# A change to a kernel

A Trainium2 kernel in raw Bass. Each change is traced through the code before it is run; then its result is given, and at the end why.

## The inputs

From the reference program:

~~~python
D_MODEL = 2048
BATCH = 1
SEQ = 256
DEPTH = 1
CTX_LEN = 256
GRID_W = 64
N_BRANCH = 4
BRANCH_W = D_MODEL // N_BRANCH
GROUP_W = 128
N_GROUPS = BRANCH_W // GROUP_W
N_IN_SLICES = 8
IN_W = N_IN_SLICES * BRANCH_W
POOL_WINDOWS = (2, 4, 8, 16)
CHUNK = 128
CONV_W = 4
LRU_C = 8.0
NA_HEADS = N_GROUPS
NA_HEAD_DIM = GROUP_W
NA_WIN_R = 8
NA_WIN_C = 16
D_FF = -(-(8 * D_MODEL) // (3 * 256)) * 256
EPS = 1e-6
NEG_INF = -1e30
kernel_name = "hybrid_pool_sgu_rglru_natten_gated_merge"
_drawn_inputs = setup_inputs
def setup_inputs(seed: int = 0) -> dict:
    key = jax.random.key(seed)
    ks = jax.random.split(key, 32)
    f32 = jnp.float32
    D = D_MODEL
    def nrm(k, shape, std):
        return jax.random.normal(k, shape, f32) * std
    a_c = jax.random.uniform(ks[21], (DEPTH, 2, BRANCH_W), f32, 0.9, 0.999)
    a_base = a_c ** (1.0 / LRU_C)
    return {
        "x": nrm(ks[0], (BATCH, SEQ, D), 1.0),
        "c": nrm(ks[1], (BATCH, D), 1.0),
        "ctx": nrm(ks[2], (BATCH, CTX_LEN, D), 1.0),
        "c_ctx": nrm(ks[3], (D,), 1.0),
        "w_mod": nrm(ks[4], (DEPTH, D, 6 * D), 0.5 * D ** -0.5),
        "b_mod": nrm(ks[5], (DEPTH, 6 * D), 0.02),
        "g_mix": 1.0 + nrm(ks[6], (DEPTH, D), 0.02),
        "g_ffn": 1.0 + nrm(ks[7], (DEPTH, D), 0.02),
        "g_final": 1.0 + nrm(ks[8], (D,), 0.02),
        "w_in": nrm(ks[9], (DEPTH, D, IN_W), D ** -0.5),
        "w_pool": nrm(ks[10], (DEPTH, N_GROUPS, GROUP_W, GROUP_W), GROUP_W ** -0.5),
        "pool_scale": 1.0 + nrm(ks[11], (DEPTH, BRANCH_W), 0.1),
        "gmlp_ln_g": 1.0 + nrm(ks[12], (DEPTH, BRANCH_W), 0.02),
        "w_sp": nrm(ks[13], (DEPTH, N_GROUPS, CHUNK, CHUNK), CHUNK ** -0.5),
        "b_sp": 1.0 + nrm(ks[14], (DEPTH, N_GROUPS, CHUNK), 0.1),
        "conv_w": nrm(ks[15], (DEPTH, CONV_W, BRANCH_W), CONV_W ** -0.5),
        "conv_b": nrm(ks[16], (DEPTH, BRANCH_W), 0.02),
        "w_rg": nrm(ks[17], (DEPTH, 2, N_GROUPS, GROUP_W, GROUP_W), GROUP_W ** -0.5),
        "b_rg": nrm(ks[18], (DEPTH, 2, BRANCH_W), 0.1),
        "w_ig": nrm(ks[19], (DEPTH, 2, N_GROUPS, GROUP_W, GROUP_W), GROUP_W ** -0.5),
        "b_ig": nrm(ks[20], (DEPTH, 2, BRANCH_W), 0.1),
        "lru_lam": jnp.log(a_base) - jnp.log1p(-a_base),
        "rpb": nrm(ks[22], (DEPTH, NA_HEADS, 2 * NA_WIN_R - 1, 2 * NA_WIN_C - 1), 0.1),
        "w_branch": nrm(ks[23], (DEPTH, N_BRANCH, BRANCH_W, D), BRANCH_W ** -0.5),
        "w_gate": nrm(ks[24], (DEPTH, D, N_BRANCH, D), D ** -0.5),
        "w_out": nrm(ks[25], (DEPTH, D, D), D ** -0.5),
        "w_ffn_gate": nrm(ks[26], (DEPTH, D, D_FF), D ** -0.5),
        "w_ffn_up": nrm(ks[27], (DEPTH, D, D_FF), D ** -0.5),
        "w_ffn_down": nrm(ks[28], (DEPTH, D_FF, D), D_FF ** -0.5),
    }
def setup_inputs(seed=0):
    import zlib
    import numpy as np
    out = dict(_drawn_inputs(seed))
    spreads = {}
    factors = {'g_mix': 5.79,
     'g_ffn': 33.597,
     'g_final': 23.021,
     'pool_scale': 14.576,
     'gmlp_ln_g': 67.16,
     'b_sp': 14.015,
     'b_rg': 23.971,
     'b_ig': 20.673,
     'rpb': 200.0,
     'conv_b': 10.387}
    for name, (base, spread) in spreads.items():
        noise = np.random.default_rng([zlib.crc32(name.encode()), seed]).standard_normal(out[name].shape)
        drawn = base * np.exp(spread * noise) if base else spread * noise
        out[name] = __import__('jax').numpy.asarray(drawn.astype(out[name].dtype))
    for name, factor in factors.items():
        out[name] = (out[name] * factor).astype(out[name].dtype)
    return out
~~~

## The kernel

This version passes the check below. Parts that the changes do not touch are left out, as marked.

~~~python
from contextlib import ExitStack
import numpy as np
import concourse.bass as bass
from concourse import mybir
F32 = mybir.dt.float32
F32R = mybir.dt.float32r
ALU = mybir.AluOpType
ACT = mybir.ActivationFunctionType
AX_X = mybir.AxisListType.X
P = 128
D = 2048
T = 256
KT = D // P
BW = 512
G4 = BW // P
# ... lines 16 to 20 left out
GRID = 64
# ... lines 22 to 28 left out
EPS = 1e-6
MASKED = -1e30
NDR = 7
PITCH = 128
# ... lines 33 to 58 left out
CST_MASK, CST_N = 128, 192
# ... lines 60 to 62 left out
MOD2_0, EARLY, MOD_TILES = 24, 2, 3 * KT
MOD_AT = [[t for t in range(MOD_TILES) if 4 + t * 32 // MOD_TILES == w] for w in range(BLK)]
# ... lines 65 to 70 stand in the diff
    def did(self, ins):
        ins.then_inc(self.sem, 1)
        self.n += 1
        return ins
    def wait(self, back=0):
        n = self.n - back
        self.eng.wait_ge(self.sem, n if self.i is None else n + self.i * self.per)
    def enter(self, i, first, per):
# ... lines 79 to 84 left out
def build(nc, x, c, ctx, c_ctx, w_mod, b_mod, g_mix, g_ffn, g_final, w_in, w_pool, pool_scale,
# ... lines 86 to 88 left out
    with ctxs:
        def sb(name, shape, dt=F32):
            return ctxs.enter_context(nc.sbuf_tensor(name, shape, dt))
# ... lines 92 to 94 left out
        HI = sb("HI", [P, RING, PC], F32R)
        LO = sb("LO", [P, RING, PC], F32R)
# ... lines 97 to 104 stand in the diff
        PA = sb("PA", [P, P])
        PB = sb("PB", [P, PB_N])
        MC1 = sb("MC1", [P, 2 * KT, 2])
        A1 = sb("A1", [P, KT, 2])
        MC2 = sb("MC2", [P, 4 * KT])
        A2 = sb("A2", [P, KT])
        EPSC = sb("EPSC", [P, 1])
        ST = sb("ST", [P, 64])
        LRC = sb("LRC", [P, 8, 8])
        MR = sb("MR", [P, 2, BW])
# ... lines 115 to 120 left out
        KTT = ATT[:, 0:2048].rearrange("p (h t) -> p h t", h=G4)
        VAL = ATT[:, 2048:4096].rearrange("p (s n) -> p s n", s=4)
        QT = ATT[:, 4096:5120].rearrange("p (h t) -> p h t", h=G4)
        TB = ATT[:, 5120:6656].rearrange("p (h j n) -> p h j n", h=G4, j=6)
        PT = ATT[:, 6656:8704].rearrange("p (h j t) -> p h j t", h=2, j=4)
        S4 = ATT[:, 0:4096].rearrange("p (n e) -> p n e", n=NB)
        MG = ATT[:, 4096:8192].rearrange("p (f e) -> p f e", f=4)
        LT = ATT[:, 4096:8192].rearrange("p (u a e) -> p u a e", u=2, a=4)
        ACC = ATT[:, 0:4096].rearrange("p (n e) -> p n e", n=4)
# ... lines 130 to 135 stand in the diff
        SHP = BR[:, 8704:9216].rearrange("p (k n) -> p k n", k=KT)
        RAWX = BR[:, 9216:12288].rearrange("p (s e) -> p s e", s=3)
        CROW = BR[0:2 * KT, 8192:8320]
        SCP = BR[:, 12288:12800].rearrange("p (k n) -> p k n", k=KT)
        PICK = BR[:, 12800:12804]
        KEYS_SUM = BR[:, 4096:6144]
        VALUES_SUM = BR[:, 6144:8192]
        LP = BR[:, 0:2080].rearrange("p (g s w) -> p g s w", g=G4, s=2)
        LG = BR[:, 2080:3104]
        RC = BR[:, 2080:3104].rearrange("p (g t) -> p g t", g=G4)
        U = BR[:, 3104:4128].rearrange("p (g t) -> p g t", g=G4)
        V = BR[:, 4128:5152].rearrange("p (s n) -> p s n", s=2)
        ZP = BR[:, 5152:6240].rearrange("p (g w) -> p g w", g=G4)
        Z = BR[:, 6240:7264].rearrange("p (b e) -> p b e", b=2)
        YF = BR[:, 7264:8288].rearrange("p (g t) -> p g t", g=G4)
        PR = BR[:, 6240:8288].rearrange("p (u e) -> p u e", u=4)
        SW = BR[:, 8288:11360].rearrange("p (m n) -> p m n", m=24)
# ... lines 153 to 159 stand in the diff
        ACCG = BR[:, 4096:6144].rearrange("p (m n) -> p m n", m=4)
        MR4 = BR[:, 8192:10240].rearrange("p (s e) -> p s e", s=4)
        ACCB = BR[:, 10368:11904].rearrange("p (s e) -> p s e", s=3)
        JUNK = ATT[:, 8192:8704]
        TMP = ATT[:, 7168:8192].rearrange("p (s n) -> p s n", s=2)
        DG = ATT[:, 7168:7424].rearrange("p (s n) -> p s n", s=2)
# ... lines 166 to 172 stand in the diff
            b, w = 4 + u // 2 % 2 * 2, P if u < 8 else T
# ... lines 174 to 178 left out
        def mod_raw(p):
            slots = [RAWX[:, j, :] for j in range(3)] + [MR.rearrange("p s e -> p (s e)"), ACCM.rearrange("p s e -> p (s e)")]
            slots += [BR[:, j * PC:(j + 1) * PC] for j in range(4)]
# ... lines 182 to 184 left out
        toeplitz = nc.dram_tensor("toeplitz_rows", [NB * NDR * GRID * PITCH], F32, kind="Internal").ap()
# ... lines 186 to 189 left out
        used = sem("piece_used")
        own_a, own_v = sem("act_own"), sem("dve_own")
        S = {}
        def s(name):
            if name not in S:
                S[name] = sem(name)
            return S[name]
# ... lines 197 to 205 left out
        def _(sp):
            def mod_piece(ch, j):
                p, col = 8 * ch + j, (1 - j % 2) * D + ch * CW
                if p >= MOD_RING:
                    sp.wait_ge(s("mod1_used"), p - MOD_RING + 1)
                elif p >= 5:
                    sp.wait_ge(s("x_turned"), 4 * ((p - 5) // 2 + 1))
                sp.dma_start(mod_raw(p).rearrange("p (t n) -> p t n", n=CW), v_mod[:, j // 2, :, col:col + CW])\
                    .then_inc(mod1_landed[p % MOD_RING], 16)
            def input_piece(p):
                kind, q = INPUTS[p]
                if p >= RING:
                    sp.wait_ge(lo_done, p + 1)
# ... lines 219 to 221 left out
            def piece(p, j, view, q, col):
                sp.wait_ge(lo_done, p + 1)
# ... lines 224 to 226 left out
            for k in range(4):
                sp.dma_start(XTOK[:, k, :], tokens[k]).then_inc(s(f"tokens{k}"), 16)
# ... lines 229 to 257 left out
            with sp.Fori(1, FC - 1) as m:
# ... lines 259 to 261 left out
                for j in range(8):
                    sp.wait_ge(lo_done, base + 8 + j + 1)
# ... lines 264 to 275 left out
            for t in range(2):
                for n in (1, 0, 2, 3):
                    if n:
# ... lines 279 to 287 stand in the diff
                    (PAROW, PA_GMIX, g_mix[0].rearrange("(a n) -> a n", n=P)),
# ... lines 289 to 295 left out
]
            for dst, r0, src in rows:
                n = src.shape[0]
                pool.dma_start(dst[r0:r0 + n, :], src).then_inc(s("rows_in"), 16)
# ... lines 300 to 309 left out
            for half in range(2):
                for h in range(NB):
                    src = bass.AP(toeplitz.tensor, (h * NDR + 1 - half) * GRID * PITCH + GRID - 1,
                                  [[PITCH - 1, GRID], [GRID * PITCH, 6], [1, GRID]])
                    pool.dma_start(TB[half * GRID:(half + 1) * GRID, h, :, :], src).then_inc(s("tb_in"), 16)
            for i, (m0, src) in enumerate(((0, w_pool[0]), (4, w_sp[0]), (8, w_rg[0].rearrange("a g p n -> (a g) p n")),
                                           (16, w_ig[0].rearrange("a g p n -> (a g) p n")))):
                n = src.shape[0]
                pool.dma_start(SW[:, m0:m0 + n, :], src.rearrange("m p n -> p m n")).then_inc(s("small_in"), 16)
            pool.dma_start(LNG, gmlp_ln_g.to_broadcast([P, BW])).then_inc(s("small_in"), 16)
            pool.dma_start(BSP, b_sp.rearrange("a g n -> a (g n)").to_broadcast([P, BW])).then_inc(s("small_in"), 16)
            pool.dma_start(RC.rearrange("p g t -> p (g t)"), rc.rearrange("(a n) -> a n", a=1).to_broadcast([P, 4 * T]))\
                .then_inc(s("small_in"), 16)
            def mod_group(g, slots, ring, landed, first):
                for k in range(KT):
                    pool.wait_ge(s("mod_used"), g * KT + (k + 3 - ring))
# ... lines 326 to 333 left out
            pool.wait_ge(s("branches_made"), 1)
# ... lines 335 to 349 left out
        def _(act):
            own = Own(act, own_a)
            def high(base4, j):
# ... lines 353 to 361 stand in the diff
                    act.wait_ge(s("xt_act"), 8)
                    act.wait_ge(s("xt_dve"), 8)
                for k in (2 * q, 2 * q + 1):
                    if k == 1:
                        act.wait_ge(landed[0], 16)
                        act.activation(HI[:, 0, 0:BW], RAW[:, 0, 0:BW], ACT.Copy).then_inc(s("first_hi"), 1)
# ... lines 368 to 371 left out
                    act.activation(H[:, :, k, 0, :], XT[:, :, k, :], ACT.Copy).then_inc(s("h_hi"), 1)
                    if k == 1:
                        act.activation(HI[:, 0, BW:2 * BW], RAW[:, 0, BW:2 * BW], ACT.Copy).then_inc(hi_done, 1)
            def rows_columns(k):
                for b in (4 * k, 4 * k + 2):
                    act.wait_ge(s("x_turned"), b + 1)
                    act.activation(XT[:, b // 8, b % 4 * 4:b % 4 * 4 + 4, b // 4 % 2 * P:b // 4 % 2 * P + P],
                                   ps[:, b % 4, :].rearrange("p (k t) -> p k t", k=4), ACT.Copy).then_inc(s("xt_act"), 1)
            def partial_sums(dst, last):
                act.wait_ge(used, last + 1 + 4)
                for b in range(4):
                    act.activation(dst[:, b * BW:(b + 1) * BW], ps[:, b, :], ACT.Copy).then_inc(s("partial_set"), 1)
            act.activation(ST[:, 58:59], EPSC[:, 0:1], ACT.Sqrt)
            for k in range(4):
# ... lines 386 to 390 left out
                if k == 3:
                    act.wait_ge(s("c_turned"), 1)
                    act.activation(ST[:, 16:48], ps[:, 6, 0:2 * KT], ACT.Sigmoid).then_inc(s("sigc"), 1)
# ... lines 394 to 396 left out
            for ch in range(CHUNKS):
# ... lines 398 to 407 left out
                act.activation(MROW, ps[:, 6, 0:CW], ACT.Copy).then_inc(s("mrow"), 1)
# ... lines 409 to 414 left out
            def evac_win(n):
                sl = WIN_ORDER[n]
                if sl != S_LRU:
                    act.wait_ge(used, STARTED + 4 if n == 1 else 8 * n + 8 + 4)
# ... lines 419 to 422 left out
                elif sl == S_LRU:
                    for g in range(G4):
                        if g < 3:
                            act.wait_ge(s("lru_slice"), g + 1)
                        else:
                            act.wait_ge(used, 8 * n + 8 + 4)
# ... lines 429 to 443 left out
            def gate(f, n, b):
                act.wait_ge(used, f * BLK + (MIX0 + 8 * n + 8 + 4))
# ... lines 446 to 454 left out
            def straight(w):
# ... lines 456 to 474 left out
                for half, w0 in enumerate((ATT_A, ATT_B)):
# ... lines 476 to 480 left out
                    if w == w0 + 11:
                        for u in range(4):
# ... lines 483 to 485 left out
                            act.activation(PT[:, u // 2, :, u % 2 * P:u % 2 * P + P],
                                           ps[:, 4 + u, :].rearrange("p (j t) -> p j t", j=4), ACT.Copy).then_inc(s("pt"), 1)
                    if w == w0 + 16:
                        for hh in range(2):
                            act.wait_ge(s("att_av"), 2 * half + hh + 1)
                            act.wait_ge(used, 8 * 3 + 8 + 4)
                            act.activation(Y[:, 12 + 2 * half + hh, 0, :], ps[:, 4 + 2 * hh, 0:T], ACT.Copy).then_inc(s("att_hi"), 1)
                if w == SMALL_MM + 4:
                    act.wait_ge(s("pool_mm"), 1)
                    for g in range(G4):
                        act.activation(Y[:, g, 0, :], ps[:, 4 + g // 2, g % 2 * T:g % 2 * T + T], ACT.Copy,
                                       scale=PB[:, PB_PS + g:PB_PS + g + 1]).then_inc(s("pool_hi"), 1)
# ... lines 498 to 503 stand in the diff
                for g in range(G4):
                    if w in (LRU_AT[g] + 5, LRU_AT[g] + 6):
                        for d in (w - LRU_AT[g] - 5,):
                            n = 2 * g + d
                            act.wait_ge(s("lru_mm"), n + 1)
# ... lines 509 to 526 left out
                    if w == LRU_AT[g] + 12:
                        act.wait_ge(s("lru_float"), g + 1)
                        act.activation(Y[:, 8 + g, 0, :], HS, ACT.Copy).then_inc(s("lru_hi"), 1)
# ... lines 530 to 534 left out
            def merged(f):
                src = pair(6).rearrange("p b e -> p (b e)") if f == 3 else MG[:, f, :]
                return src.rearrange("p (k t) -> p k t", k=4)
            def merged_high(f):
# ... lines 539 to 542 left out
                act.wait_ge(used, MIX0 + 3 * BLK + 32 + 4)
                act.activation(HX[:, 4 * f:4 * f + 4, 0, :], merged(f), ACT.Copy).then_inc(s("mg_hi"), 1)
# ... lines 545 to 559 left out
            def square(n):
                act.wait_ge(s("xm_new"), n + 1)
                for t in range(2):
                    if n or t:
# ... lines 564 to 573 stand in the diff
                        square(n - 1)
            def square_last(t):
# ... lines 576 to 582 left out
            def h2_high(u):
# ... lines 584 to 589 left out
                act.activation(HX[:, k:k + 2, 0, tokens], HF[:, k:k + 2, tokens], ACT.Copy).then_inc(s("h2_hi"), 1)
# ... lines 591 to 609 left out
            def ffn_gate(m, last):
                act.wait_ge(used, last + 1 + 4)
# ... lines 612 to 614 left out
            def hidden_high(m, hid=HID):
                act.wait_ge(s("hid_turned"), m + 1)
                act.activation(hid[:, :, 0, :], pair(2).rearrange("p b (k t) -> p (b k) t", k=2), ACT.Copy).then_inc(s("hid_hi"), 1)
# ... lines 618 to 621 left out
            with act.Fori(1, FC - 1) as m:
                base = LOOP0 - 24 + m * 24
                for w in range(24):
                    high((LOOP0 - 24) // 4 + m * 6, w)
                    if w == 5:
                        hidden_high(m - 1)
                    if w == 11:
# ... lines 629 to 634 stand in the diff
                    ffn_gate(FC - 1, PRE0 + 7)
                if w == 20:
                    hidden_high(FC - 1, HIDL)
            for i in range(8):
# ... lines 639 to 647 left out
                if n == 3:
# ... lines 649 to 653 left out
                    act.activation(OTOK[:, 0, t, :], OTOK[:, 0, t, :], ACT.Copy, scale=ST[:, 10 + t:11 + t]).then_inc(s("rows_act"), 1)
        @block.vector
        def _(dve):
            own = Own(dve, own_v)
            tt, ts, stt = dve.tensor_tensor, dve.tensor_scalar, dve.scalar_tensor_tensor
# ... lines 659 to 661 left out
            dve.memset(EPSC[:, :], EPS).then_inc(lo_done, 1)
            dve.memset(ST[:, 57:58], 0.0).then_inc(lo_done, 1)
            dve.memset(ST[:, 55:56], 0.0).then_inc(s("mod_used"), 1)
            dve.memset(ST[:, 56:57], 0.0).then_inc(s("mod_used"), 1)
# ... lines 666 to 668 left out
            own.did(dve.memset(SCP, 0.0))
# ... lines 670 to 676 stand in the diff
                tt(SCF[:, :, :], ps[:, 6, 0:2 * KT].rearrange("p (w k) -> p w k", w=2),
# ... lines 678 to 702 left out
            def input_low(q):
                for k in (2 * q, 2 * q + 1):
# ... lines 705 to 708 left out
                    tt(H[:, :, k, 1, :], XT[:, :, k, :], H[:, :, k, 0, :], ALU.subtract).then_inc(s("h_lo"), 1)
# ... lines 710 to 717 left out
            for k in range(4):
                dve.wait_ge(s("rms"), k + 1)
                own.did(dve.reciprocal(ST[:, 4 + k:5 + k], ST[:, 4 + k:5 + k])); own.wait()
                ts(XTOK[:, k, :], XTOK[:, k, :], ST[:, 4 + k:5 + k], None, ALU.mult).then_inc(s("rows_scaled"), 1)
# ... lines 722 to 745 left out
            def split_low(hi_sem, n, lo, src, hi_ap, done):
                dve.wait_ge(s(hi_sem), n)
                tt(lo, src, hi_ap, ALU.subtract).then_inc(s(done), 1)
            def mod_tile(g, k, acc):
                if isinstance(g, int) and g < EARLY:
                    src = MR[:, k % 2, :]
                    dve.wait_ge(s(f"mod_landed{k % 2}"), g * (KT // 2 * 16) + 16 * (k // 2 + 1))
                else:
                    src = MR4[:, k % 4, :]
# ... lines 755 to 767 left out
            def straight(w):
# ... lines 769 to 834 left out
                if w == 56:
# ... lines 836 to 841 left out
                    for t in range(2):
                        tt(V[:, t, :], V[:, t, :], LNG, ALU.mult).then_inc(s("vn"), 1)
                if w in POOL_AT:
                    g, win = POOL_AT.index(w), POOL_WINDOWS[POOL_AT.index(w)]
                    if g == 0:
                        dve.wait_ge(s("win_read"), 3)
                        dve.wait_ge(s("small_in"), 16 * 7)
                        dve.wait_ge(s("p_turned"), 8)
                    cur, nxt = Z[:, 0, :], Z[:, 1, :]
                    own.did(tt(cur[:, 1:ZW], ZP[:, g, 0:ZW - 1], ZP[:, g, 1:ZW], ALU.add)); own.wait()
                    a, b, step = 1, ZW, 1
                    while 2 * step < win:
                        own.did(tt(nxt[:, a + step:b - step], cur[:, a:b - 2 * step], cur[:, a + 2 * step:b], ALU.add)); own.wait()
# ... lines 855 to 858 left out
                if w == 69:
# ... lines 860 to 863 left out
                    own.did(ts(g3, g3, 0.044715, 1.0, ALU.mult, ALU.add)); own.wait()
# ... lines 865 to 869 left out
                if w == SMALL_MM + 5:
                    dve.wait_ge(s("pool_mm"), 1)
                    for g in range(G4):
                        if g == 0:
                            dve.wait_ge(s("pool_hi"), 4)
                        stt(Y[:, g, 1, :], ps[:, 4 + g // 2, g % 2 * T:g % 2 * T + T], PB[:, PB_PS + g:PB_PS + g + 1],
                            Y[:, g, 0, :], ALU.mult, ALU.subtract).then_inc(s("pool_lo"), 1)
                if w == SMALL_MM + 4:
                    dve.wait_ge(s("pool_mm"), 1)
                    dve.wait_ge(s("sgu_mm"), 1)
# ... lines 880 to 886 left out
                for g in range(G4):
                    if w in (LRU_AT[g] + 7, LRU_AT[g] + 8):
                        z = Z[:, g % 2, :]
                        for d in (w - LRU_AT[g] - 7,):
# ... lines 891 to 895 left out
                            own.did(stt(TH, EA, 1.0, TH, ALU.add, ALU.mult)); own.wait()
                            stt(TH, EA, 1.0, TH, ALU.add, ALU.mult).then_inc(s("lru_w"), 1)
                    if w in (LRU_AT[g] + 9, LRU_AT[g] + 11):
                        for d in ((w - LRU_AT[g] - 9) // 2,):
# ... lines 900 to 903 left out
                            if d == 0:
                                dve.tensor_tensor_scan(R, EA, I, 0.0, ALU.mult, ALU.add).then_inc(s("lru_scan"), 1)
                            else:
# ... lines 907 to 909 left out
                                dve.tensor_tensor_scan(R[:, T:2 * T][:, ::-1], EA[:, T:2 * T][:, ::-1], I[:, T:2 * T][:, ::-1],
                                                       R[:, 0:1], ALU.mult, ALU.add).then_inc(s("lru_scan"), 1)
                    if w == LRU_AT[g] + 11:
# ... lines 913 to 915 left out
                        own.did(tt(HS, LT[:, 0, 0, T:2 * T], LT[:, 1, 0, T:2 * T], ALU.add)); own.wait()
# ... lines 917 to 922 stand in the diff
                    dve.wait_ge(s("win_read"), 2)
# ... lines 924 to 927 left out
                    own.did(ts(z, LP[:, g, :, 0:T], PB[:, PB_CW + g:PB_CW + g + 1], PB[:, PB_CB + g:PB_CB + g + 1], ALU.mult, ALU.add))
                    for k in range(1, CONV):
# ... lines 930 to 933 left out
                        else:
                            i.then_inc(s("conv"), 1)
            def merge(f, n, b):
                dve.wait_ge(used, f * BLK + (MIX0 + 34 + 2 * n + 4))
# ... lines 938 to 945 left out
                else:
# ... lines 947 to 949 left out
                    tt(m, m, flat(S4[:, n, :]), ALU.add).then_inc(s("merge_add"), 1)
# ... lines 951 to 955 left out
            dve.wait_ge(s("lru_lo"), 4)
# ... lines 957 to 963 stand in the diff
                          HX[:, 4 * f:4 * f + 4, 0, :], "mg_lo")
            def mixed_block(f, turns):
                for w in range(BLK):
                    low(f * BLK + (MIX0 + w), w % 4)
                    for t in MOD_AT[w]:
                        mod_tile(f * 3 + (t // KT - 1), t % KT, ACCB[:, t // KT, :])
                    if w in MOD_READ_AT[:turns]:
                        mod_columns(f * 3 + (MOD_READ_AT.index(w) - 2), 4)
# ... lines 972 to 985 left out
            mixed_block(3, 1)
# ... lines 987 to 992 stand in the diff
                dve.wait_ge(s("gate1_spread"), 1 + n // 3)
                own.did(tt(GROW[n], ps[:, 4 + n, :], GROW[n], ALU.add)); own.wait()
                dve.memset(ST[:, 50 + n:51 + n], 0.0).then_inc(s("gate1_rows"), 1)
            def residual(n):
# ... lines 997 to 999 left out
                dve.wait_ge(used, OUT0 + 8 * n + 8 + 4)
                own.did(tt(TMP, pair(2 * (n % 2)), GROW[n].unsqueeze(1).to_broadcast([P, 2, BW]), ALU.mult)); own.wait()
                xm = XM[:, :, n * BW:(n + 1) * BW]
                tt(xm, xm, TMP, ALU.add).then_inc(s("xm_new"), 1)
            for n in range(4):
                for j in range(8):
# ... lines 1006 to 1008 left out
                    if n == 0 and j < 2:
# ... lines 1010 to 1015 stand in the diff
                        mod_tile(11, 8 * n + j - 8, ACCB[:, 0, :])
# ... lines 1017 to 1022 left out
            a2()
# ... lines 1024 to 1030 stand in the diff
                own.did(tt(TMP[:, t, :], ps[:, 2 + t, :], GROW[3], ALU.mult))
            def last_added(t):
                own.wait()
                xm = XM[:, t, 3 * BW:4 * BW]
                tt(xm, xm, TMP[:, t, :], ALU.add).then_inc(s("xm_new"), 1)
# ... lines 1036 to 1038 left out
            def rstd_diagonal(t):
                dve.wait_ge(s("rms2"), t + 1)
                own.did(dve.reciprocal(ST[:, 24 + t:25 + t], ST[:, 24 + t:25 + t])); own.wait()
                ts(DG[:, t, :], IDENT, ST[:, 24 + t:25 + t], None, ALU.mult).then_inc(s("rstd_diag"), 1)
            def h2_odd(u):
# ... lines 1044 to 1046 left out
                ts(HF[:, k, tokens], odd, A2[:, k:k + 1], MC2[:, k:k + 1], ALU.mult, ALU.add).then_inc(s("h2_odd"), 1)
# ... lines 1048 to 1081 left out
            def hidden(m, last):
                dve.wait_ge(used, last + 1 + 4)
# ... lines 1084 to 1089 left out
            def down(m, n, last):
                dve.wait_ge(used, last + 1 + 4)
                dve.wait_ge(s("down_read"), m * 4 + (n + 1))
                tt(flat(ACC[:, n, :]), pair(4 + 2 * (n % 2)), flat(ACC[:, n, :]), ALU.add).then_inc(s("down_read"), 1)
# ... lines 1094 to 1122 left out
            def final_add(n):
# ... lines 1124 to 1126 left out
                own.did(tt(xm, xm, acc, ALU.add)); own.wait()
            def final_down(n):
                dve.wait_ge(used, PRE0 + 16 + 2 * ENDING.index((FC - 1, n)) + 2 + 4)
                xm = XM[:, :, n * BW:(n + 1) * BW]
                own.did(tt(TMP, pair(4 + 2 * (n % 2)), GROW[n].unsqueeze(1).to_broadcast([P, 2, BW]), ALU.mult)); own.wait()
                tt(xm, xm, TMP, ALU.add).then_inc(s("xf_new"), 1)
                dve.wait_ge(s("xf_new"), n + 1)
                tt(OTOK[:, n, :, :], xm, GFB[:, n * BW:(n + 1) * BW].unsqueeze(1).to_broadcast([P, 2, BW]), ALU.mult)\
                    .then_inc(s("y_new"), 1)
            for w in range(32):
                low(PRE0 + w, w)
                if w == 3:
# ... lines 1139 to 1144 stand in the diff
                    dve.wait_ge(s("down_read"), 4 * (FC - 1))
                if w in (14, 16, 18, 22):
                    final_add((14, 16, 18, 22).index(w))
# ... lines 1148 to 1150 left out
                    hidden(FC - 1, PRE0 + 15)
# ... lines 1152 to 1159 stand in the diff
                if w == 27:
                    final_down(1)
                if w == 31:
# ... lines 1163 to 1169 stand in the diff
                own.did(tt(TMP[:, t, :], ps[:, 6 + t, :], GROW[3], ALU.mult)); own.wait()
                tt(xm, xm, TMP[:, t, :], ALU.add).then_inc(s("xf_new"), 1)
                dve.wait_ge(s("xf_new"), 4 + t)
# ... lines 1173 to 1179 stand in the diff
                dve.reciprocal(ST[:, 10 + t:11 + t], ST[:, 10 + t:11 + t]).then_inc(s("rstd3"), 1)
                dve.wait_ge(s("rstd3"), t + 1)
                dve.wait_ge(s("y_new"), 4 + t)
                for n in (1, 2, 3):
                    ts(OTOK[:, n, t, :], OTOK[:, n, t, :], ST[:, 10 + t:11 + t], None, ALU.mult).then_inc(s("rows_dve"), 1)
# ... lines 1185 to 1187 left out
        def _(pe):
            mm = pe.matmul
# ... lines 1190 to 1192 left out
            def rows3(o, wh, wl, xh, xl, first, last):
                mm(o, wh, xh, start=first, stop=False, skip_group_check=True)
                mm(o, wh, xl, start=False, stop=False, skip_group_check=True)
                return mm(o, wl, xh, start=False, stop=last, skip_group_check=True)
# ... lines 1197 to 1201 left out
            def piece(p, j, moving, outs, k0, first, last):
# ... lines 1203 to 1208 left out
                i.then_inc(used, 1)
            def piece_rows(p, j, lhs, outs, k0, first, last):
# ... lines 1211 to 1218 left out
                i.then_inc(used, 1)
# ... lines 1220 to 1223 left out
            def both(k):
                return H[:, :, k, 0, :], H[:, :, k, 1, :]
            def only_x(k):
                return HX[:, k, 0, :], HX[:, k, 1, :]
# ... lines 1228 to 1235 stand in the diff
            def params_turn():
# ... lines 1237 to 1269 left out
            def input_units():
                for p, (kind, q) in enumerate(INPUTS):
                    if p:
                        ready(p)
                    for t in range(2):
# ... lines 1275 to 1280 left out
                        for f in range(4):
# ... lines 1282 to 1293 left out
                            if t == 1 and f == 3:
                                i.then_inc(used, 1)
# ... lines 1296 to 1316 left out
            def mod_turn(g, acc, bank):
                pe.wait_ge(s("mod_used"), g * KT + (KT + 2))
# ... lines 1319 to 1321 left out
            def straight(w):
# ... lines 1323 to 1327 left out
                if w == 36:
                    pe.wait_ge(s("win_read"), 2)
                    pe.wait_ge(s("small_in"), 16 * 7)
# ... lines 1331 to 1359 left out
                if w == SMALL_MM:
# ... lines 1361 to 1366 left out
                    pe.wait_ge(s("vn"), 2)
                    pe.wait_ge(s("wspt"), 1)
                    for t in range(2):
                        for g in range(G4):
                            i = mm(ps[:, 6 + t, g * P:g * P + P], V[:, t, g * P:g * P + P], WSPT[:, g, :], start=g == 0,
                                   stop=True, skip_group_check=True)
# ... lines 1373 to 1386 stand in the diff
                ready(p)
                for t in range(2):
                    wh, wl = HI[:, p % RING, t * BW:(t + 1) * BW], LO[:, p % RING, t * BW:(t + 1) * BW]
                    for q, b in enumerate(VALUE_BANKS):
                        if t == 0 and b == 4:
                            pe.wait_ge(s("win_read"), 1)
                        i = rows3(ps[:, b, :], *turned_tokens(8 + t, q), wh, wl, t == 0, False)
                i.then_inc(used, 1)
            def lru_piece(p, j):
# ... lines 1396 to 1401 left out
                i.then_inc(used, 1)
            def pool_first(p):
# ... lines 1404 to 1410 left out
                i.then_inc(used, 1)
            for n, sl in enumerate(WIN_ORDER):
# ... lines 1413 to 1423 left out
                for j in range(4 if sl == S_VAL else 0, 8):
                    p = WIN0 + 8 * n + j
                    k0, first, last = 2 * j, j == 0, j == 7
# ... lines 1427 to 1474 left out
            pe.wait_ge(s("branches_made"), 1)
            def mixed_block(f, turns):
                base = MIX0 + f * BLK
                for n in range(NB):
# ... lines 1479 to 1482 left out
                    for w in gate_group(base, n):
# ... lines 1484 to 1486 left out
                        if w in MOD_TURN_AT[:turns]:
                            i = MOD_TURN_AT.index(w) - 1
                            pe.wait_ge(s("mod_read"), f * 3 + (i - 1))
                            mod_turn(f * 3 + (i - 1), ACCB[:, i % 3, :], 4)
# ... lines 1491 to 1495 left out
                    branch_group(base, n)
# ... lines 1497 to 1508 stand in the diff
                for t in range(2):
                    wh, wl = HI[:, j % RING, t * BW:(t + 1) * BW], LO[:, j % RING, t * BW:(t + 1) * BW]
                    xh, xl = lhs(k0 + t, q)
                    i = rows3(o, xh, xl, wh, wl, first and t == 0, last and t == 1)
                if q:
                    i.then_inc(used, 1)
# ... lines 1515 to 1547 left out
                        gate1_spread(3, 1)
            for q in range(2):
# ... lines 1550 to 1556 stand in the diff
                for w in range(4):
                    pe.wait_ge(s("h2_lo"), 4 * q + w + 1)
# ... lines 1559 to 1591 left out
            with pe.Fori(1, FC - 1) as m:
# ... lines 1593 to 1595 left out
                for n in range(4):
                    pe.wait_ge(s("down_read"), m * 4 + (n - 1))
# ... lines 1598 to 1608 stand in the diff
                m, n = ENDING[i]
                hid = HIDL if m == FC - 1 else HID
                for j in range(2):
# ... lines 1612 to 1618 left out
                    if q:
                        d.then_inc(used, 1)
# ... lines 1621 to 1633 left out
            pe.wait_ge(s("xf_new"), 2)
            for q in range(2):
# ... lines 1636 to 1642 stand in the diff
def shape_constants():
    cst = np.zeros((P, CST_N), np.float32)
    cst[:, 0:P] = np.eye(P)
# ... lines 1646 to 1648 left out
    cst[:, CST_MASK:CST_MASK + GRID] = np.tile(np.where(ok, 0.0, MASKED), (2, 1))
# ... lines 1650 to 1652 left out
def kernel(**inputs):
# ... lines 1654 to 1657 left out
    cst, rc = shape_constants()
# ... lines 1659 to 1666 left out
~~~

## The check

Each version is built for the chip and then run in the instruction-level simulator with its race detector on. The run must end, and the outputs must be finite and agree with the reference within bounds. A version can fail by a data race, a semaphore race, a deadlock, NaN or inf, wrong values, a read of memory that it has not written, or a refusal by the build. The simulator fills memory that was never written with NaN and refuses most reads of bytes that still belong to an earlier tile.

## Change 1, to the kernel above

~~~diff
--- before.py
+++ after.py
@@ -65,6 +65,7 @@
 MOD_TURN_AT, MOD_READ_AT, MG_TURN_AT = (2, 17, 28), (6, 21, 32), 8
 BRANCH = (0, 1, 3, 2)
 LRU_AT = (66, 73, 80, 87)
+LRU_SPLIT_AT = (53, 55, 56, 59)
 class Own:
     def __init__(self, eng, sem):
         self.eng, self.sem, self.n, self.i, self.per = eng, sem, 0, None, 0
@@ -97,8 +98,11 @@
         H = sb("H", [P, 2, KT, 2, T], F32R)
         HX = H[:, 1, :, :, :]
         Y = H[:, 0, :, :, :]
+        GATES_HI = Y[:, 8:12, :, :].rearrange("p g l (h n) -> p g l h n", h=2)
         HID = H[:, 0, 0:G4, :, :]
         HIDL = H[:, 0, G4:2 * G4, :, :]
+        SUMS_HI = [[H[:, 0, 8 * g + n, :, :].rearrange("p l t -> p (l t)") for n in range(4)] for g in range(2)]
+        SUMS_LO = [[H[:, 0, 8 * g + 4 + n, :, :].rearrange("p l t -> p (l t)") for n in range(4)] for g in range(2)]
         SCF = sb("SCF", [P, 2, KT])
         CST = sb("CST", [P, CST_N])
         IDENT = CST[:, 0:P]
@@ -130,6 +134,8 @@
         SG = ATT[:, 4096:5120]
         TG = ATT[:, 5120:6144]
         HD = ATT[:, 6144:7168]
+        with nc.sbuf_tensor("BRR", [P, 12896], F32R) as BRR:
+            pass
         BR = sb("BR", [P, 12896])
         XTOK = BR[:, 0:8192].rearrange("p (s n) -> p s n", s=4)
         MROW = BR[:, 8192:8448]
@@ -153,7 +159,11 @@
         WSPT = BR[:, 11360:11872].rearrange("p (g n) -> p g n", g=G4)
         LNG = BR[:, 11872:12384]
         BSP = BR[:, 12384:12896]
-        HS = BR[:, 11360:11616]
+        HS = BR[:, 12384:12640]
+        ZH = BRR[:, 11872:12384]
+        ZL = BRR[:, 11360:11872]
+        GATES = SW[:, 8:24, :].rearrange("p (w d g) n -> p g w d n", w=2, d=2)
+        GATES_LO = BRR[:, 9312:11360].rearrange("p (w d g n) -> p g w d n", w=2, d=2, g=G4)
         XM = BR[:, 0:4096].rearrange("p (s n) -> p s n", s=2)
         HF = BR[:, 4096:8192].rearrange("p (k t) -> p k t", k=KT)
         DIAG = BR[:, 4096:6144].rearrange("p (k n) -> p k n", k=KT)
@@ -166,7 +176,7 @@
         GROW = (MR[:, 0, :], MR[:, 1, :], ACCM[:, 0, :], ACCM[:, 1, :])
         GROWS = (MR.rearrange("p s e -> p (s e)"), ACCM.rearrange("p s e -> p (s e)"))
         GFB = BR[:, 10368:12416]
-        ONES = BR[:, 10240:10240 + P]
+        ONES_F, ONES = BR[:, 10240:10240 + P], BRR[:, 10240:10240 + P]
         OTOK = ATT[:, 0:4096].rearrange("p (n s e) -> p n s e", n=4, s=2)
         ps = ctxs.enter_context(nc.psum_tensor("ps", [P, 8, BW], F32))
         def h2_unit(u):
@@ -279,9 +289,8 @@
                         sp.wait_ge(s("rows_dve"), 3 * t + n)
                     else:
                         sp.wait_ge(s("rows_act"), t + 1)
-                    sp.dma_start(out[0, t * P:(t + 1) * P, n * BW:(n + 1) * BW], OTOK[:, n, t, :]).then_inc(s(f"stored{t}"), 16)
-            for t in range(2):
-                sp.wait_ge(s(f"stored{t}"), 64)
+                    sp.dma_start(out[0, t * P:(t + 1) * P, n * BW:(n + 1) * BW], OTOK[:, n, t, :]).then_inc(s("stored"), 16)
+            sp.wait_ge(s("stored"), 128)
         @block.gpsimd
         def _(pool):
             rows = [(PAROW, 0, b_mod[0].rearrange("(a n) -> a n", n=P)),
@@ -353,9 +362,9 @@
                 act.wait_ge(landed[j % RING], base4 * 16 + 16 * (j // 4 + 1))
                 act.wait_ge(used, base4 * 4 + j + 1)
                 act.activation(HI[:, j % RING, :], RAW[:, j % RING, :], ACT.Copy).then_inc(hi_done, 1)
-            act.dma_start(CST[:, :], cst).then_inc(s("cst_in"), 16)
-            act.dma_start(CROW[0:KT, :], c[0].rearrange("(a n) -> a n", n=P)).then_inc(s("crow_in"), 16)
-            act.dma_start(CROW[KT:2 * KT, :], c_ctx.rearrange("(a n) -> a n", n=P)).then_inc(s("crow_in"), 16)
+            act.dma_start(CST[:, :], cst).then_inc(s("consts_in"), 16)
+            act.dma_start(CROW[0:KT, :], c[0].rearrange("(a n) -> a n", n=P)).then_inc(s("consts_in"), 16)
+            act.dma_start(CROW[KT:2 * KT, :], c_ctx.rearrange("(a n) -> a n", n=P)).then_inc(s("consts_in"), 16)
             act.wait_ge(s("consts_set"), 1)
             def input_tiles(q):
                 if q == 0:
@@ -498,6 +507,19 @@
                 if w == SMALL_MM + 5:
                     act.wait_ge(s("sgu_float"), 1)
                     act.activation(Y[:, 4:8, 0, :], YF, ACT.Copy).then_inc(s("sgu_hi"), 1)
+                if w in LRU_SPLIT_AT:
+                    g = LRU_SPLIT_AT.index(w)
+                    act.wait_ge(s("small_in"), 16 * 7)
+                    act.wait_ge(used, 8 * 3 + 8 + 4)
+                    act.activation(GATES_HI[:, g], GATES[:, g], ACT.Copy).then_inc(s("gates_hi"), 1)
+                if w + 2 in LRU_AT:
+                    g = LRU_AT.index(w + 2)
+                    act.wait_ge(s("conv"), g + 1)
+                    if g:
+                        act.wait_ge(s("lru_mm"), 2 * g)
+                    else:
+                        act.wait_ge(s("vn"), 2)
+                    act.activation(ZH, Z[:, g % 2, :], ACT.Copy).then_inc(s("conv_hi"), 1)
                 if w == 70:
                     act.wait_ge(s("gelu_arg"), 1)
                     act.activation(S4[:, 3, :], S4[:, 3, :], ACT.Sigmoid, scale=2.0 * (2.0 / np.pi) ** 0.5).then_inc(s("gelu_sig"), 1)
@@ -564,10 +586,17 @@
                         act.wait_ge(s("sq"), 2 * n + t)
                     act.activation(JUNK, XM[:, t, n * BW:(n + 1) * BW], ACT.Square,
                                    accum_out=ST[:, 16 + 4 * t + n:17 + 4 * t + n]).then_inc(s("sq"), 1)
+            def sums_high(g, n, src, groups):
+                act.wait_ge(s("mod_used"), groups * KT + 2)
+                act.activation(SUMS_HI[g][n], src, ACT.Copy).then_inc(s("sums_hi"), 1)
             for n in range(4):
                 for j in range(8):
                     w = 8 * n + j
                     high((OUT0 + 8 * n) // 4, j)
+                    if w < 3:
+                        sums_high(0, w, ACCB[:, w, :], 11)
+                    if w == 24:
+                        sums_high(0, 3, ACCB[:, 0, :], 12)
                     if w == 5:
                         merged_high(3)
                     if n and j == 6:
@@ -629,6 +658,8 @@
                         ffn_gate(m, base + 7)
             for w in range(32):
                 high(PRE0 // 4, w)
+                if w < 4:
+                    sums_high(1, w, ACCG[:, w, :], 16)
                 if w == 5:
                     hidden_high(FC - 2)
                 if w == 11:
@@ -670,7 +701,7 @@
             own.did(dve.memset(SHP, 0.0)); own.wait()
             dve.wait_ge(lo_done, 4)
             dve.memset(ST[:, 50:51], 0.0).then_inc(s("consts_set"), 1)
-            dve.wait_ge(s("cst_in"), 16)
+            dve.wait_ge(s("consts_in"), 48)
             own.did(dve.reduce_sum(PICK, IDENT.rearrange("p (g j) -> p j g", g=4)[:, 0:4, :], AX_X)); own.wait()
             def conditions():
                 dve.wait_ge(s("sigc"), 1)
@@ -917,6 +948,16 @@
                         tt(HS, HS, LG[:, g * T:g * T + T], ALU.mult).then_inc(s("lru_float"), 1)
                     if w == LRU_AT[g] + 13:
                         split_low("lru_hi", g + 1, Y[:, 8 + g, 1, :], HS, Y[:, 8 + g, 0, :], "lru_lo")
+                if w - 4 in LRU_SPLIT_AT:
+                    g = LRU_SPLIT_AT.index(w - 4)
+                    split_low("gates_hi", g + 1, GATES_LO[:, g], GATES[:, g], GATES_HI[:, g], "gates_lo")
+                if w + 1 in LRU_AT:
+                    g = LRU_AT.index(w + 1)
+                    if g:
+                        dve.wait_ge(s("lru_mm"), 2 * g)
+                    else:
+                        dve.wait_ge(s("sgu_mm"), 1)
+                    split_low("conv_hi", g + 1, ZL, Z[:, g % 2, :], ZH, "conv_lo")
                 if w + 3 in LRU_AT:
                     g = LRU_AT.index(w + 3)
                     z = Z[:, g % 2, :].rearrange("p (s t) -> p s t", s=2)
@@ -957,7 +998,7 @@
             own.did(dve.tensor_copy(ACCB[:, 2, :], ACCM[:, 1, :]))
             own.wait()
             dve.memset(ST[:, 61:62], 0.0).then_inc(s("mg_set"), 1)
-            dve.memset(ONES, 1.0).then_inc(s("branches_made"), 1)
+            dve.memset(ONES_F, 1.0).then_inc(s("branches_made"), 1)
             def merged_low(f):
                 src = pair(6).rearrange("p b e -> p (b e)") if f == 3 else MG[:, f, :]
                 split_low("mg_hi", f + 1, HX[:, 4 * f:4 * f + 4, 1, :], src.rearrange("p (k t) -> p k t", k=4),
@@ -987,6 +1028,8 @@
             def a2():
                 dve.wait_ge(s("mod_read"), 8)
                 stt(A2[:, :], MC2[:, KT:2 * KT], 1.0, PA[:, PA_GFFN:PA_GFFN + KT], ALU.add, ALU.mult).then_inc(s("a2"), 1)
+            def sums_low(g, n, src):
+                split_low("sums_hi", 4 * g + n + 1, SUMS_LO[g][n], src, SUMS_HI[g][n], "sums_lo")
             def gate1_row(n):
                 if n == 0:
                     dve.wait_ge(s("bias_in"), 32)
@@ -1010,6 +1053,10 @@
                         merge(3, 2 + j, 2 * j)
                     if n == 0 and j == 5:
                         merged_low(3)
+                    if 8 * n + j in (2, 3, 4):
+                        sums_low(0, 8 * n + j - 2, ACCB[:, 8 * n + j - 2, :])
+                    if 8 * n + j == 25:
+                        sums_low(0, 3, ACCB[:, 0, :])
                     if 8 * n + j in (8, 9, 10):
                         gate1_row(8 * n + j - 8)
                     if 8 <= 8 * n + j < 24:
@@ -1024,7 +1071,7 @@
             dve.wait_ge(s("a2"), 1)
             def last_scaled(t):
                 if t == 0:
-                    dve.wait_ge(s("out_half"), 1)
+                    dve.wait_ge(s("half_done"), 1)
                 else:
                     dve.wait_ge(used, OUT0 + 32 + 4)
                 dve.wait_ge(s("gate1_rows"), 4)
@@ -1139,6 +1186,9 @@
                     hidden(FC - 2, PRE0 - 1)
                 if w == 6:
                     hidden_low(FC - 2)
+                if w in (2, 4, 5, 7):
+                    n = (2, 4, 5, 7).index(w)
+                    sums_low(1, n, ACCG[:, n, :])
                 if w in (11, 13):
                     gate2_rows((w - 11) // 2)
                 if w == 14:
@@ -1152,8 +1202,8 @@
                 if w == 20:
                     hidden_low(FC - 1, HIDL)
                 if w == 21:
-                    dve.memset(ST[:, 3:4], EPS).then_inc(s("eps_set"), 1)
-                    dve.memset(ST[:, 7:8], EPS).then_inc(s("eps_set"), 1)
+                    own.did(dve.memset(ST[:, 3:4], EPS))
+                    own.did(dve.memset(ST[:, 7:8], EPS))
                 if w == 25:
                     dve.wait_ge(s("gfb_in"), 16)
                     final_down(0)
@@ -1163,7 +1213,7 @@
                     final_down(2)
             def last_rows(t):
                 if t == 0:
-                    dve.wait_ge(s("last_half"), 1)
+                    dve.wait_ge(s("half_done"), 2)
                 else:
                     dve.wait_ge(used, PRE0 + 32 + 4)
                 xm = XM[:, t, 3 * BW:4 * BW]
@@ -1173,7 +1223,7 @@
                 tt(OTOK[:, 3, t, :], xm, GFB[:, 3 * BW:4 * BW], ALU.mult).then_inc(s("y_new"), 1)
                 if t == 0:
                     dve.wait_ge(s("sqf"), 6)
-                    dve.wait_ge(s("eps_set"), 2)
+                    own.wait()
                     for u in range(2):
                         dve.reduce_sum(ST[:, 8 + u:9 + u], ST[:, 4 * u:4 * u + 4], AX_X).then_inc(s("sum_f"), 1)
                 dve.wait_ge(s("rms3"), t + 1)
@@ -1228,8 +1278,7 @@
             def turned_tokens(k, q):
                 a = slice(q % 2 * P, q % 2 * P + P)
                 return H[:, q // 2, k, 0, a], H[:, q // 2, k, 1, a]
-            pe.wait_ge(s("cst_in"), 16)
-            pe.wait_ge(s("crow_in"), 32)
+            pe.wait_ge(s("consts_in"), 48)
             turn(ps[:, 6, 0:2 * KT], CROW).then_inc(s("c_turned"), 1)
             for b in range(4):
                 turn(ps[:, b, 0:P], IDENT).then_inc(used, 1)
@@ -1373,14 +1422,15 @@
                     i.then_inc(s("sgu_mm"), 1)
                 for g in range(G4):
                     if w == LRU_AT[g]:
-                        pe.wait_ge(s("conv"), g + 1)
+                        pe.wait_ge(s("gates_lo"), g + 1)
+                        pe.wait_ge(s("conv_lo"), g + 1)
                         pe.wait_ge(s("pool_lo"), 4)
                         pe.wait_ge(s("sgu_float"), 1)
                         if g:
                             pe.wait_ge(s("lru_i"), 2 * g)
                         for d in range(2):
-                            mm(ps[:, 4 + 2 * d, :], SW[:, 8 + 4 * d + g, :], Z[:, g % 2, :], start=True, stop=True)
-                            mm(ps[:, 5 + 2 * d, :], SW[:, 16 + 4 * d + g, :], Z[:, g % 2, :], start=True, stop=True)\
+                            rows3(ps[:, 4 + 2 * d, :], GATES_HI[:, g, 0, d, :], GATES_LO[:, g, 0, d, :], ZH, ZL, True, True)
+                            rows3(ps[:, 5 + 2 * d, :], GATES_HI[:, g, 1, d, :], GATES_LO[:, g, 1, d, :], ZH, ZL, True, True)\
                                 .then_inc(s("lru_mm"), 1)
             win_wait = {5: 2, 6: 3, 7: 4}
             def values_first(p):
@@ -1497,12 +1547,15 @@
             with pe.Fori(1, 3) as f:
                 mixed_block(f, 3)
             mixed_block(3, 1)
+            def spread(g, n):
+                mm(ps[:, 4 + n, :], ONES, SUMS_HI[g][n], start=True, stop=False)
+                return mm(ps[:, 4 + n, :], ONES, SUMS_LO[g][n], start=False, stop=True)
             def gate1_spread(first, count):
-                pe.wait_ge(s("mod_used"), (8 + first + count) * KT + 2)
+                pe.wait_ge(s("sums_lo"), first + count)
                 if first == 0:
                     pe.wait_ge(s("mg_lo"), 4)
                 for n in range(first, first + count):
-                    i = mm(ps[:, 4 + n, :], ONES, ACCB[:, n % 3, :], start=True, stop=True)
+                    i = spread(0, n)
                 i.then_inc(s("gate1_spread"), 1)
             def row_pass(p, j, lhs, q, o, k0, first, last):
                 ready(p)
@@ -1550,7 +1603,7 @@
                 for j in (6, 7):
                     i = row_pass(OUT0 + 24 + j, j, tokens_of(HX), q, ps[:, 2 + q, :], 2 * j, False, j == 7)
                 if q == 0:
-                    i.then_inc(s("out_half"), 1)
+                    i.then_inc(s("half_done"), 1)
             h2_turn(0)
             h2_turn(1)
             for q in range(2):
@@ -1598,11 +1651,11 @@
                     down_group(base + (8 + 2 * n), n, n)
                 up_pieces(m, base + 16)
             gate_pieces(FC - 1, PRE0)
-            pe.wait_ge(s("mod_used"), 16 * KT + 2)
+            pe.wait_ge(s("sums_lo"), 8)
             pe.wait_ge(s("down_read"), 4 * (FC - 1))
             for half in range(2):
                 for n in (2 * half, 2 * half + 1):
-                    i = mm(ps[:, 4 + n, :], ONES, ACCG[:, n, :], start=True, stop=True)
+                    i = spread(1, n)
                 i.then_inc(s("gate2_spread"), 1)
             up_pieces(FC - 1, PRE0 + 8)
             def ending_half(i, q):
@@ -1636,7 +1689,7 @@
                 ending_half(6, q)
                 d = ending_half(7, q)
                 if q == 0:
-                    d.then_inc(s("last_half"), 1)
+                    d.then_inc(s("half_done"), 1)
 _INS = ['x', 'c', 'ctx', 'c_ctx', 'w_mod', 'b_mod', 'g_mix', 'g_ffn', 'g_final', 'w_in', 'w_pool', 'pool_scale',
         'gmlp_ln_g', 'w_sp', 'b_sp', 'conv_w', 'conv_b', 'w_rg', 'b_rg', 'w_ig', 'b_ig', 'lru_lam', 'rpb',
         'w_branch', 'w_gate', 'w_out', 'w_ffn_gate', 'w_ffn_up', 'w_ffn_down']
~~~

### Trace

1. Hunks, in order.
 - `LRU_SPLIT_AT` is a new schedule: 53, 55, 56, 59.
 - `GATES_HI` views `Y[:, 8:12]`. `SUMS_HI`/`SUMS_LO` view `H[:, 0]`, k 0-15.
 - `BRR` is an F32R tensor opened and closed just before `BR`, same shape.
 - `HS` moves to BR 12384:12640. `ZH` is 11872:12384, `ZL` 11360:11872, `GATES_LO` 9312:11360.
 - `ONES` gets F32 and F32R names.
 - `stored0/1` become `stored`; `cst_in`/`crow_in` become `consts_in`; `out_half`/`last_half` become `half_done`; `eps_set` becomes own counts.
 - Act gains `gates_hi`, `conv_hi`, `sums_hi`; DVE gains `gates_lo`, `conv_lo`, `sums_lo`.
 - PE replaces the LRU matmuls and the ones-spreads by split F32R ones, banks 4-7.

2. Merged semaphores. `stored`: 8 stores x 16 = 128, and the only wait is 128, the full total. `consts_in`: 3 x 16 = 48, and both readers wait for 48. The Trainium skill's DMA page warns that an intermediate value on a shared semaphore proves nothing; no intermediate value is awaited here. `half_done` is raised twice, both times by PE in program order, and DVE waits 1 then 2. All three close on the full or monotone counts.

3. `eps_set`. The two memsets now count in `own`. `last_rows(0)` runs `own.wait()` just before `reduce_sum(ST[:, 8 + u...])`, and wait with `back=0` asks for every own increment so far. The memsets at w 21 are therefore complete. Closed.

4. `BRR`. Question: does it lie on `BR`'s bytes? It is allocated in a `with` that exits at once, and a tensor of identical byte size (12896 x 4) follows. The context frees it on exit, so the same offset is expected; the allocator's lines are not printed. Peak space does not grow. The one read written under the other name is `ONES`: `dve.memset(ONES_F, 1.0)` writes BR 10240:10368, and PE reads it as F32R. If the addresses differed this would be a read of bytes that the memset had not written; if a producer check follows dtypes by name it could be refused. 1.0 is exact in any reduced fp32 form. The remaining risk sits here.

5. `GATES` indices. SW starts at 8288, so m = 8 is at 8288 + 1024 = 9312, where `GATES_LO` starts; 16 x 128 ends it at 11360. With `(w d g)`, m = 8 + 8w + 4d + g, which reproduces the old `8 + 4*d + g` and `16 + 4*d + g`. `GATES_LO` thus overwrites its own source element for element. `GATES_HI[:, g]` has shape [P, 2, 2, 128], matching `GATES[:, g]`. Closed: the layouts agree.

6. Is Y[:, 8:12] free at act w = 53? It is the `H[:, 0]` input. Act waits `used >= 36`, the same threshold under which `att_hi` writes `Y[:, 12...]`. The pieces that read `H[:, 0]` after n = 3 are partly left out; the printed threshold names window group 3. The source is loaded: `small_in` 7 x 16 = 112 is the total of 4 + 1 + 1 + 1 DMAs. The low halves at DVE w 57, 59, 60, 63 wait `gates_hi` 1..4 from act 53, 55, 56, 59. Later `lru_hi` overwrites Y[8+g] at `LRU_AT[g] + 12`, behind `lru_float`, which depends on the gate matmuls. No overlap found.

7. `ZH`, first trip: act w = 64 waits `conv` 1 (DVE w 63) and `vn` 2. ZH is LNG's place, and LNG's last readers are the two `vn` operations. `ZL` at DVE 65 is WSPT's place, and it waits `sgu_mm` 1, raised after both t loops on PE. Middle trip g = 1: act w = 71 and DVE w = 72 wait `lru_mm` 2, both raised by the PE matmuls at w 66, so ZH/ZL have been read. Last trip g = 3: act 85, `lru_mm` 6; DVE 86; PE 87. `lru_mm` is attached to the second rows3's last matmul of each d; matmuls complete in program order by the skill's tensor page, so it covers the earlier ones.

8. Could step 7 stall? At w = 71 act also has `LRU_AT[0] + 5`, which comes after `conv_hi`. The awaited `lru_mm` 2 needs only PE's g = 0 matmuls, into banks 4-7, with no act event between d = 0 and d = 1. `conv` 2 comes from DVE w = 70. No cycle.

9. `HS` at 12384:12640 is BSP. BSP's use belongs to the SGU work around `SMALL_MM + 4` on DVE, while HS is first written at DVE 77, after PE's w = 66 waited `sgu_float`. HS no longer touches ZL, which would be live for g + 1. Good.

10. SUMS group 0. `H[:, 0, 0:8]` is `Y[0:8]`, which the branch matmuls of f = 3 read. Is it free at act's OUT w = 0? `mod_used >= 11*KT + 2` alone is not enough, since the last tile falls at block w = 35. But `high(OUT0 // 4, 0)` precedes it and waits `used >= OUT0 + 1`; four counts are initial, so pieces through OUT0 - 4 are done. `merge` waits `MIX0 + 34 + 2*n + 4`, so branch n owns block pieces 32+2n and 33+2n. With a block of 40, piece 36 is done, and n = 0 and 1 ended at 35. `BRANCH = (0, 1, 3, 2)` makes those the Y[0:8] branches. The unfinished pieces read only Y[8:16]. `SUMS_LO[0]` in Y[4:8] follows through `sums_hi`. Safe, though the branch lines are left out.

11. Fourth sum: DVE tiles of group 11 run at 8..23 into `ACCB[:, 0, :]`; the first one follows `sums_low(0, 0)` at w 2, which waited act's read. Act at 24 waits 12*16 + 2 = 194; DVE low at 25; PE waits `sums_lo` 4. DVE low(25) needs pieces through OUT0 + 21. The call's exact place before the last `row_pass` group is left out; placed within the last eight pieces it does not block.

12. Group 1, k 8-15, does not meet HID (0-3) or HIDL (4-7). Act w 0..3 wait `16*KT + 2` = 258; no mod tile is printed in DVE's first 14 final steps. DVE lows at 2, 4, 5, 7; PE waits 8 after its gate pieces. `hidden_low(FC - 2)` at w 6 needs `hid_turned`; act's `hidden_high` at 5 precedes `high(6)`, so PE must turn before piece 6, ahead of its wait. No cycle.

13. Spreads: start/stop pairs per bank, two matmuls each with `ONES` [P, 128] and a [P, 512] moving operand: one bank. `ONES` overlays old GATES_LO bytes, but its memset follows the DVE wait on `lru_lo` 4. All operands are F32R and the output is fp32 PSUM. The values keep hi + lo, so precision stays near the other split products.

14. Weighing: no printed line yields a race, a stall or bad numbers. The riskiest access is the F32R read of `ONES`/`BRR` over bytes that `BR` owns, supported by the identical allocation and by `branches_made`. Next is the write of `SUMS_HI[0]` over Y, closed by `high` waiting `used >= OUT0 + 1`. The forecast is a pass, with a build refusal the main alternative.

Verdict before the run: it passes the check (chance of passing: 77 in 100).

### Result

The version read memory that it had not written, or went out of bounds.

~~~text
RuntimeError: Attempt to read data for sbuf tensor BRR (id: 24) accessed memory that's potentially conflicting with
  - BR (line 92, 
~~~

## Trying a fix

The message names a read through `BRR` of bytes that conflict with `BR`; it is cut inside "(line 92,", a position given for `BR`, and names no columns. `BRR` leaves its `with` before `BR` of the same size, 12896 x 4 = 51584 bytes per partition, is allocated, so `BRR` is a released tensor under a live one. The change set this off. `ONES` shows the mismatch plainly: `ONES_F` is written through `BR`, then read through `BRR`. `ZH`, `ZL` and `GATES_LO` share the construction; which read came first is not shown. The repair needs one owner with an F32R view. Viewing `BR` mends all four places, while a live second tensor would need another 51584 bytes. For `ONES`, a copy whose output is F32R follows its memset.

~~~diff
--- before.py
+++ after.py
@@ -135,7 +135,6 @@
         TG = ATT[:, 5120:6144]
         HD = ATT[:, 6144:7168]
-        with nc.sbuf_tensor("BRR", [P, 12896], F32R) as BRR:
-            pass
         BR = sb("BR", [P, 12896])
+        BRR = BR[:, :].bitcast(F32R)
         XTOK = BR[:, 0:8192].rearrange("p (s n) -> p s n", s=4)
         MROW = BR[:, 8192:8448]
@@ -999,5 +998,6 @@
             own.wait()
             dve.memset(ST[:, 61:62], 0.0).then_inc(s("mg_set"), 1)
-            dve.memset(ONES_F, 1.0).then_inc(s("branches_made"), 1)
+            own.did(dve.memset(ONES_F, 1.0)); own.wait()
+            dve.tensor_copy(ONES, ONES_F).then_inc(s("branches_made"), 1)
             def merged_low(f):
                 src = pair(6).rearrange("p b e -> p (b e)") if f == 3 else MG[:, f, :]
~~~

All accesses now belong to `BR`, with unchanged columns and no added space. The copy waits for its memset, and `branches_made` still rises once. The view rests on a dtype cast that no printed line uses, and the build may object to F32R operands in a tensor declared F32, or to older F32 writes on those bytes. Overlaps that the stopped run did not reach may now show as races. A pass remains more likely than not. Chance of passing: 66 in 100.

The patched version was refused by the build.

~~~text
DOES NOT COMPILE: [INTERNAL_ERROR] [NCC_INLA001] Unhandled exception with message: === BIR verification failed ===
Reason: Instruction output is consumed by FP32r matmult I-7923 but is not rounded to FP32r
Instruction: I-52
Opcode: DMACopy
Instruction Source: (DMACopy: I-52)Source Kernel "kernel:"File "kernel.py",line 237
Output index: 0
Argument AP:
Access Pattern: [[12896,128],[1,2048]]
Offset: 0
Memory Location: {BR}@SB<0,177056>(128x51584)#Internal DebugInfo: <BR||[128, 12896]>
[cut]
~~~

### A second try, on top of the first

The run shows that the first patch fell short: the cast exists, but the build asks for rounding on the whole of `BR`. I-52 is a DMACopy of 2048 columns from offset 0, which is likely the first load of `XTOK`. Offset 0 to 2048 meets no F32R view, yet I-7923 is charged with it; the message is cut. The F32R matmul operands therefore need their own tensor, as `BRR` was. The first cause was too wide: `ZH`, `ZL` and `GATES_LO` are written and read through `BRR`, while `ONES` was written only through `BR`, which fits the first message. The repair restores `BRR` at its address and keeps the copy. That copy reads `ONES_F` through `BR` and writes `ONES` through `BRR`, as `GATES_LO` is written over `GATES`.

~~~diff
--- before.py
+++ after.py
@@ -135,6 +135,7 @@
         TG = ATT[:, 5120:6144]
         HD = ATT[:, 6144:7168]
+        with nc.sbuf_tensor("BRR", [P, 12896], F32R) as BRR:
+            pass
         BR = sb("BR", [P, 12896])
-        BRR = BR[:, :].bitcast(F32R)
         XTOK = BR[:, 0:8192].rearrange("p (s n) -> p s n", s=4)
         MROW = BR[:, 8192:8448]
~~~

Change 1 built with this allocation, and the added `tensor_copy` gives `ONES` an F32R writer in `BRR`, so the build should accept it again. The matmul then reads bytes last written through the name it reads. The copy waits for the memset on `own`, and `branches_made` keeps its count. The main risk is a check that refuses every read of the released `BRR`; a race not yet reached comes next. Chance of passing: 77 in 100.

The patched version passed the check.

The pass confirms that `ONES` may be read once written through `BRR`; the patched version was not run on a chip. It meets the ownership rule by writing the same 1.0 again in place, with one copy and one wait added. The matmuls read the same bytes as in change 1, so the patch only quiets the check. The first try's "would need another 51584 bytes" is false: columns 9312 to 12384, which hold all four ranges, take 3072 x 4 = 12288. "Viewing `BR` mends all four places" is false too: `ZH`, `ZL` and `GATES_LO` needed no mending, and the view made the build refuse.

## Why change 1 failed

The deciding rule comes from the check's text: most reads of bytes that still belong to another tensor are refused, and a matmul's read of `ONES` is one of these, so the last write must go through the name that is read. Before the change `ONES` was written through `BR` and read through `BR` by F32 matmuls. The second refusal gives the build's rule for a writer such as that DMACopy: it must round when its tensor feeds F32R matmuls. A chip holds bytes, not tensor names, and 1.0 has the same bits either way, so likely only the checker objects.

The trace in hindsight. Step 4 went wrong. It found the very pair, "`dve.memset(ONES_F, 1.0)` writes BR 10240:10368, and PE reads it as F32R", then asked whether the addresses agree and named a refusal only as a producer check on dtypes, without applying the check's rule on who owns the bytes. Step 14 repeated the error by taking "the identical allocation" as support: identical placement, with the write under one name and the read under the other, is what makes the refusal.

Step 13 closed the operand on a `memset` ordered after `lru_lo`; order was right, the name was not.

Step 10 is loose: that n = 0 and 1 are the Y[0:8] branches rests on `BRANCH` being branch order, whose lines are left out, and its block of 40 is not printed. Step 6 rests on left-out readers of `H[:, 0]` too. The patched version keeps both places unchanged and passes, so the simulator found no fault there.

To carry over. When a second SBUF tensor is laid over another's bytes, check for each range that the last write before a read goes through the same tensor name; equal addresses and a semaphore do not satisfy this simulator.
